# A change to a kernel

A Trainium2 kernel in raw Bass. Each change is traced through the code before it is run; then its result is given, and at the end why.

## The inputs

From the reference program:

~~~python
D_MODEL = 1024
BATCH = 1
SEQ = 256
DEPTH = 1
MIX_WIDTH = D_MODEL
PLE_DIM = 256
DA_WIDTH = MIX_WIDTH // 2
DA_HEADS = 4
DA_V_DIM = DA_WIDTH // DA_HEADS
DA_HEAD_DIM = DA_V_DIM // 2
ROT_DIM = DA_HEAD_DIM // 4
ROPE_THETA = 500000.0
Q_BLOCK = 128
HG_WIDTH = MIX_WIDTH - DA_WIDTH
HG_HEADS = 4
HG_KEY_DIM = HG_WIDTH // HG_HEADS
HG_VAL_DIM = HG_WIDTH // HG_HEADS
CHUNK = 64
D_FF = 2816
CONV_WIDTH = 3
EPS = 1e-6
IN_SPLIT_SIZES = (
    DA_HEADS * 2 * DA_HEAD_DIM,
    DA_HEADS * 2 * DA_HEAD_DIM,
    DA_HEADS * DA_V_DIM,
    HG_HEADS * HG_KEY_DIM,
    HG_HEADS * HG_KEY_DIM,
    HG_HEADS * HG_KEY_DIM,
    HG_HEADS * HG_VAL_DIM,
    HG_HEADS * HG_VAL_DIM,
)
IN_COLS = sum(IN_SPLIT_SIZES)
IN_SPLIT_POINTS = tuple(int(c) for c in np.cumsum(IN_SPLIT_SIZES)[:-1])
HEAD_DIM = 64
FOX_HEADS = 8
DSA_HEADS = 8
IDX_HEADS = 8
IDX_DIM = 32
TOPK_MAX = 256
ROPE_FRACTION = 4
N_SUBLAYERS = 3
NORM_EPS = 1e-6
FOX_WIDTH = FOX_HEADS * HEAD_DIM
def setup_inputs(seed=0):
    out = dict(first_inputs(seed))
    for name, value in second_inputs(seed + 1).items():
        if name != "x":
            out[name + "_2"] = value
    return out
def setup_inputs(seed=0):
    import zlib
    import numpy as np
    out = dict(_drawn_inputs(seed))
    spreads = {}
    factors = {'lam_q1': 8.0,
     'lam_k2': 2.871,
     'hg_lb_gamma': 3.599,
     'hg_norm_g': 2.838,
     'ffn_conv_b': 5.91,
     'norm_ple_g': 7.328,
     'ada_b_2': 3.561,
     'norm_g_2': 4.03,
     'fox_f_bias_2': 64.0,
     'fox_qk_g_2': 8.0,
     'dsa_qk_g_2': 8.0}
    for name, (base, spread) in spreads.items():
        noise = np.random.default_rng([zlib.crc32(name.encode()), seed]).standard_normal(out[name].shape)
        drawn = base * np.exp(spread * noise) if base else spread * noise
        out[name] = jnp.asarray(drawn.astype(out[name].dtype))
    for name, factor in factors.items():
        out[name] = (out[name] * factor).astype(out[name].dtype)
    return out
~~~

## The kernel

This version passes the check below. Parts that the changes do not touch are left out, as marked.

~~~python
from contextlib import ExitStack
import numpy as np
import concourse.bass as bass
from concourse import mybir
ALU = mybir.AluOpType
ACT = mybir.ActivationFunctionType
F32 = mybir.dt.float32
F32R = mybir.dt.float32r
I32 = mybir.dt.int32
AXX = mybir.AxisListType.X
P = 128
S = 256
TT = S // P
D = 1024
# ... lines 15 to 20 stand in the diff
TOPK = S // 4
LAMBDA_INIT = 0.2
THETA = 500000.0
IN1, OUT1, FFN1, PLE, PGATE = 0, 16, 20, 53, 54
FFN2, IN2, BRANCH, OUT2, FFN3, CHUNKS = 58, 91, 110, 114, 118, 151
RING = 3
# ... lines 27 to 37 left out
ROWS_B = [("ada_b", 72), ("norm_g", 24), ("c", 8), ("gamma", 16), ("foxg", 2), ("dsag", 2)]
# ... lines 39 to 45 left out
COL_B, NROW_B = offsets(ROWS_B)
# ... lines 47 to 78 left out
def two_blocks(nc, A, out):
    with ExitStack() as ctx:
# ... lines 81 to 85 left out
        def sem(name):
            if name not in sems:
                sems[name] = ctx.enter_context(nc.semaphore(name))
            return sems[name]
        raw = [sb(f"raw{r}", [2048]) for r in range(RING)]
        whi = [sb(f"whi{r}", [2048], F32R) for r in range(RING)]
        wlo = [sb(f"wlo{r}", [2048], F32R) for r in range(RING)]
        adacc = sb("adacc", [512])
        xT = sb("xT", [KT, S])
        hh = sb("hh", [KT, S], F32R)
        hl = sb("hl", [KT, S], F32R)
# ... lines 97 to 103 left out
        colsB = sb("colsB", [NROW_B])
        modT = sb("modT", [72])
# ... lines 106 to 109 left out
        ones = sb("ones", [P])
# ... lines 111 to 118 left out
        def region():
            at = [0]
            def take(*shape):
                n = int(np.prod(shape))
                v = scr[:, at[0]:at[0] + n]
                at[0] += n
                assert at[0] <= SCR, at[0]
                if len(shape) == 2:
                    return v.rearrange("p (a b) -> p a b", b=shape[1])
                if len(shape) == 3:
                    return v.rearrange("p (a b c) -> p a b c", b=shape[1], c=shape[2])
                if len(shape) == 4:
                    return v.rearrange("p (a b c d) -> p a b c d", b=shape[1], c=shape[2], d=shape[3])
                return v
            return take
        psA = ps("psA", [4, 512])
        psX = ps("psX", [4, 512])
        psW = psX[:, 0:3, :]
        psS = psX[:, 3, :]
# ... lines 138 to 145 left out
        def colB(name, k=0, n=1):
            return colsB[:, COL_B[name] + k:COL_B[name] + k + n]
        eps, zero, one, nlam = (small[:, i:i + 1] for i in range(4))
        halfpi = small[:, 4:5]
# ... lines 150 to 153 left out
        condT = small[:, 32:40]
        ffb = small[0:8, 40:41]
        gmx, gex = small[:, 41:49], small[:, 48:64]
        take = region()
# ... lines 158 to 164 left out
        take = region()
# ... lines 166 to 172 left out
        AT = lf.rearrange("p (t h) s -> p t h s", t=TT)
# ... lines 174 to 180 left out
        hn_sq = at_qk[0].rearrange("p (h s) -> p h s", h=8)[:, 0:4]
        hn_rt = at_qk[0].rearrange("p (h s) -> p h s", h=8)[:, 4:8]
        hn_of = at_qk[1].rearrange("p (h s) -> p h s", h=8)[:, 0:4]
# ... lines 184 to 190 stand in the diff
        dkT, ikT, iqT = take(S), take(S), take(2, S)
        dvt2, iwt = take(TT, 64), take(TT, 8)
        gaS, gbS = take(KT, S), take(KT, S)
        Fc = take(S)
        m_sq, m_rt, m_xn = take(512), take(512), take(512)
        m_p = [take(384) for _ in range(2)]
        m_w = [take(384) for _ in range(2)]
# ... lines 198 to 205 left out
        def chunk_src(w, c0, cols=256):
            return w.rearrange("(k p) n -> p k n", p=P)[:, :, c0:c0 + cols]
        def kview(buf, k):
            return buf[:, :].rearrange("p (k n) -> p k n", k=k)
        sp_, pe_ = nc.sync, nc.tensor
        @block.sync
        def _(sp):
            def load(b, srcs, i=0):
                if b >= RING:
                    sp.wait_ge(sem("lo_ready"), b - 2 + 3 * i)
                for n, (dst, src) in enumerate(srcs):
                    sp.dma_start(dst, src).then_inc(sem(f"raw{b % 3}"), 16)
# ... lines 218 to 225 stand in the diff
            sp.dma_start(con[:, :], A["consts"]).then_inc(sem("con_loaded"), 16)
            n = 0
            rows = {
                "conv_w": A["ffn_conv_w"][0].rearrange("j (k p) -> (j k) p", p=P),
                "conv_b": A["ffn_conv_b"][0].rearrange("(k p) -> k p", p=P),
                "norm_mix": A["norm_mix_g"][0].rearrange("(k p) -> k p", p=P),
                "norm_ffn": A["norm_ffn_g"][0].rearrange("(k p) -> k p", p=P),
# ... lines 233 to 240 left out
            for table, at, dst in ((ROWS_A, COL_A, rowsA), (ROWS_B, COL_B, rowsB)):
                for name, cnt in table:
                    if name in rows:
                        sp.dma_start(dst[at[name]:at[name] + cnt, :], rows[name]).then_inc(small_load, 16)
            for name, key in (("foxg", "fox_qk_g_2"), ("dsag", "dsa_qk_g_2")):
                a = COL_B[name]
                for half in range(2):
                    sp.dma_start(rowsB[a:a + 2, 64 * half:64 * half + 64], A[key][0]).then_inc(small_load, 16)
            load(0, cols(0, A["w_in"][0], IN1_COLS[0][1]))
            sp.dma_start(posi[:, 0, :].bitcast(I32), A["positions"][0].partition_broadcast(P)).then_inc(sem("pos_loaded"), 16)
            for j in (1, 2):
                sp.dma_start(posi[:, j, :].bitcast(I32), A["positions_2"][0].partition_broadcast(P)).then_inc(sem("pos_loaded"), 16)
            for j, name in enumerate(("lam_q1", "lam_k1", "lam_q2", "lam_k2")):
                sp.dma_start(lamr[:, j, :], A[name][0].partition_broadcast(P)).then_inc(sem("pos_loaded"), 16)
            sp.dma_start(ffb, A["fox_f_bias_2"].rearrange("a h -> h a")).then_inc(sem("pos_loaded"), 16)
            load(1, cols(1, A["w_in"][0], IN1_COLS[1][1]))
            sp.dma_start(ptok, A["p"][0, 0].rearrange("(t p) d -> p t d", p=P)).then_inc(sem("p_loaded"), 16)
            for j in range(2, 16):
# ... lines 259 to 309 stand in the diff
                if what == "misc":
                    load(n, [(kview(raw[n % 3], KT)[:, :, at:at + w], chunk_src(wi, c, w)) for at, c, w in MISC[c0]])
                else:
                    load(n, cols(n, wi, c0))
            for j in range(4):
                w = A["w_br_fox_2" if j % 2 == 0 else "w_br_dsa_2"][0]
                load(BRANCH + j, [(kview(raw[(BRANCH + j) % 3], 4), chunk_src(w, 512 * (j // 2), 512))])
# ... lines 317 to 320 left out
            for t in range(TT):
                sp.wait_ge(sem("out_ready"), t + 1)
                sp.dma_start(o_v[:, t, :], xtok[:, t, :]).then_inc(sem("stored"), 16)
            sp.wait_ge(sem("stored"), 32)
        def raw_count(b, i=0):
            extra = sum(len(MISC[m]) - 1 for m in range(2) if b >= IN2 + 6 + m and (b - IN2 - 6 - m) % 3 == 0)
            return 16 * (b // 3 + 1 + extra) + 16 * i
        @block.scalar
        def _(act):
            a_ = nc.scalar
            def hi(b, i=0):
                if b >= CHUNKS:
                    return
                act.wait_ge(sem(f"raw{b % 3}"), raw_count(b, i))
                if b >= RING:
                    act.wait_ge(sem("wt_used"), b - 2 + 3 * i)
                a_.copy(whi[b % 3][:, :], raw[b % 3][:, :]).then_inc(sem("hi_ready"), 1)
            def norm(m, need, p, shift):
                act.wait_ge(sem("x_ready"), need)
                for half in range(2):
                    v = slice(4 * half, 4 * half + 4)
                    a_.activation(nb[:, v, :], xT[:, v, :], ACT.Square).then_inc(sem("sq_ready"), 1)
                act.wait_ge(sem("mean_ready"), m + 1)
                a_.activation(rootv[:, :], psS[:, 0:S], ACT.Sqrt, bias=eps).then_inc(sem("root_ready"), 1)
                if p is None:
                    return
                for k in range(KT):
                    act.wait_ge(sem("hs_ready"), KT * p + k + 1)
# ... lines 349 to 357 left out
            a_.copy(pTh[:, :, :], psW[:, 2, :].rearrange("p (k s) -> p k s", k=2)).then_inc(sem("p_hi"), 1)
            act.wait_ge(sem("reduced"), 1)
            a_.activation(trig[:, :, 1, :], red, ACT.Sin).then_inc(sem("act_set"), 1)
            a_.activation(kr, red, ACT.Abs).then_inc(sem("act_set"), 1)
            act.wait_ge(sem("act_set"), 2)
            a_.activation(trig[:, :, 0, :], kr, ACT.Sin, bias=halfpi, scale=-1.0).then_inc(sem("act_set"), 1)
            act.wait_ge(sem("cols_ready"), 1)
            a_.activation(condT, colB("c", 0, 8), ACT.Silu).then_inc(sem("act_set"), 1)
            act.wait_ge(sem("gam_ready"), 1)
            a_.activation(gex, gex, ACT.Exp).then_inc(sem("act_set"), 1)
            act.wait_ge(sem("lam_ready"), 2)
            a_.activation(lamt[:, 2:4], lamt[:, 0:2], ACT.Exp).then_inc(sem("act_set"), 1)
# ... lines 370 to 398 left out
            def head_norm(tag, src, step, o_ready, per_half):
                for half in range(2):
                    act.wait_ge(sem(o_ready), per_half * (half + 1))
                    a_.activation(hn_sq[:, 2 * half:2 * half + 2, :], src(half), ACT.Square).then_inc(sem(f"{tag}_sq"), 1)
# ... lines 403 to 428 left out
            def ffn(b, f, glu):
                def gate(nb_, i, first):
                    hi(nb_ + 2, i)
                    if glu:
                        act.wait_ge(sem("conv_ready"), FSTEP * f + 1 + i + first)
                    else:
                        act.wait_ge(sem("wt_used"), nb_ + 1 + 3 * i)
                    if f > 0 or first:
                        act.wait_ge(sem("actf_ready"), FSTEP * f + i + first)
                    if glu:
                        a_.activation(f_g, f_t, ACT.Gelu).then_inc(sem("ge_ready"), 1)
                    else:
                        a_.activation(f_g, psW[:, 0, :].rearrange("p (a s) -> p a s", a=2), ACT.Silu).then_inc(sem("ge_ready"), 1)
                def down(nb_, i, first):
                    hi(nb_ + 2, i)
                    act.wait_ge(sem("actf_ready"), FSTEP * f + 1 + i + first)
                    act.wait_ge(sem("wt_used"), nb_ + 1 + 3 * i)
                    a_.copy(oh[:, 0:2, :], f_a).then_inc(sem("fhi_ready"), 1)
                gate(b, 0, 0)
# ... lines 448 to 465 stand in the diff
                hi(b + 34)
            norm(1, 6, 1, lambda k: zero)
            a_.preload_act_table(ACT.Gelu)
            ffn(FFN1, 0, True)
            norm(2, 8, 2, lambda k: zero)
            hi(PLE + 2)
            for j in range(4):
                hi(PGATE + j + 2)
                act.wait_ge(sem("wt_used"), PGATE + j + 1)
                if j >= 2:
                    act.wait_ge(sem("x_ready"), 8 + j - 1)
                a_.activation(f_s[:, j % 2, :], psW[:, j % 3, :], ACT.Sigmoid).then_inc(sem("pg_sig"), 1)
# ... lines 478 to 482 left out
            def head_rms(n, width, post=None):
# ... lines 484 to 486 left out
                a_.activation(m_rt[:, 0:width], psS[:, 0:width], ACT.Sqrt, bias=eps).then_inc(sem("m_root"), 1)
            for j, (what, c0) in enumerate(IN2_COLS):
# ... lines 489 to 506 left out
                elif what == "fv":
                    a_.copy(fvt[:, :, c0 - 1024:c0 - 768], two).then_inc(sem("in2_read_act"), 1)
# ... lines 509 to 517 left out
            def softmax_heads(tag, base):
# ... lines 519 to 531 left out
                for c in range(2):
                    act.wait_ge(sem(f"{tag}_pv"), 4 * c + 4)
                    dst = slice(4 * base + 2 * c, 4 * base + 2 * c + 2)
                    a_.copy(oh[:, dst, :], psA[:, 2 + c, :].rearrange("p (a s) -> p a s", a=2)).then_inc(sem(f"{tag}_ohi"), 1)
# ... lines 536 to 545 left out
            for c in range(2):
                hi(BRANCH + 2 * c + 2)
                hi(BRANCH + 2 * c + 3)
                for t in range(2):
                    act.wait_ge(sem("mg_ready"), 2 * c + t + 1)
                    k = 4 * c + 2 * t
                    a_.copy(hh[:, k:k + 2, :], mg).then_inc(sem("mg_hi"), 1)
# ... lines 553 to 562 left out
        def _(dve):
            v_ = nc.vector
            chain = [0, 0, 0]
            def link(ins):
                chain[0] += 1
                ins.then_inc(sem("dve_link"), 1)
                dve.wait_ge(sem("dve_link"), chain[0] + chain[1] * chain[2])
            def lo(b, i=0):
                if b >= CHUNKS:
                    return
                dve.wait_ge(sem("hi_ready"), b + 1 + 3 * i)
                v_.tensor_tensor(wlo[b % 3][:, :], raw[b % 3][:, :], whi[b % 3][:, :].bitcast(F32),
                                 ALU.subtract).then_inc(sem("lo_ready"), 1)
            def norm(m, p, gain, shift):
                dve.wait_ge(sem("root_ready"), m + 1)
                link(v_.reciprocal(rstd[:, :], rootv[:, :]))
                def low(k):
                    dve.wait_ge(sem("hhi_ready"), KT * p + k + 1)
                    v_.scalar_tensor_tensor(hl[:, k, :], nb[:, k, :], shift(k), hh[:, k, :].bitcast(F32),
                                            ALU.add, ALU.subtract).then_inc(sem("hlo_ready"), 1)
                for k in range(KT):
                    dst, s = (nb, "hs_ready") if p is not None else (xT, "x_ready")
                    v_.scalar_tensor_tensor(dst[:, k, :], xT[:, k, :], gain(k), rstd[:, :],
                                            ALU.mult, ALU.mult).then_inc(sem(s), 1)
                    if p is not None and k:
                        low(k - 1)
                if p is not None:
                    low(KT - 1)
            v_.memset(ones1k[:, :], 1.0 / D)
            v_.memset(ones128[:, :], 1.0 / P)
# ... lines 593 to 600 stand in the diff
            v_.tensor_copy(colsB[:, :], psS[:, P:P + NROW_B]).then_inc(sem("cols_ready"), 1)
            dve.wait_ge(sem("x_tr"), 1)
            v_.tensor_copy(xT[:, 0:4, :], accv[:, 0:4, :]).then_inc(sem("x_ready"), 1)
            dve.wait_ge(sem("x_copy"), 1)
            dve.wait_ge(sem("cols_ready"), 1)
            v_.tensor_scalar(subg, colA("subln"), 1.0 - LAMBDA_INIT, None, ALU.mult).then_inc(sem("x_ready"), 1)
# ... lines 607 to 630 left out
            c1 = 6.28125
# ... lines 632 to 637 left out
            for j in range(2):
                v_.tensor_tensor_reduce(lamp[:, j, :], lamr[:, 2 * j, :], lamr[:, 2 * j + 1, :], 1.0, 0.0,
                                        ALU.mult, ALU.add, lamt[:, j:j + 1]).then_inc(sem("lam_ready"), 1)
            dve.wait_ge(sem("act_set"), 5)
# ... lines 642 to 645 left out
            v_.tensor_scalar(omlb, lb, -1.0, 1.0, ALU.mult, ALU.add).then_inc(sem("lb_ready"), 1)
            dve.wait_ge(sem("act_set"), 6)
# ... lines 648 to 677 left out
            def diffs(n):
# ... lines 679 to 689 left out
                B = LEVELS[n - 1]
                H = B // 2
                q, k = (qk[n % 2][:, i, :].rearrange("p (r b s) -> p r b s", r=8, s=B) for i in range(2))
                def rows(x, off):
                    return x.rearrange("p h t s -> p (h t) s")[:, :, off:off + P].rearrange("p r (b s) -> p r b s", s=B)
                f0, f1, b0 = rows(Ef, 0), rows(Ef, 1), rows(Eb, 0)
                nb_ = P // B
# ... lines 697 to 703 left out
            def scaled(n):
# ... lines 705 to 711 left out
                B = LEVELS[n - 1]
# ... lines 713 to 720 left out
            def place(n):
                dve.wait_ge(sem("lev_mm"), n + 1)
                for t in range(TT):
                    src = psA[:, 2 * (n % 2) + t, :].rearrange("p (h s) -> p h s", h=4)
                    if n == 0:
                        dst = AT[:, t, :, P * (1 - t):P * (1 - t) + P]
                    else:
                        dst = AT[:, t, :, P * t:P * t + P]
# ... lines 729 to 798 left out
            for j in range(4):
# ... lines 800 to 802 left out
                v_.tensor_tensor(x, x, psW[:, j % 3, :].rearrange("p (a s) -> p a s", a=2), ALU.add).then_inc(sem("x_ready"), 1)
            gatep = psW[:, 0, :].rearrange("p (a s) -> p a s", a=2)
            upp = psW[:, 1, :].rearrange("p (a s) -> p a s", a=2)
            def conv(f, nb_, i, first):
                dve.wait_ge(sem("wt_used"), nb_ + 1 + 3 * i)
                if first:
                    dve.wait_ge(sem("ge_ready"), FSTEP * f + i + first)
                for t in range(2):
                    def tap(j):
                        if isinstance(i, int):
                            return colsA[:, 22 * j + 2 * (i + first) + t:22 * j + 2 * (i + first) + t + 1]
                        return colsA[:, bass.ds(2 * i + (22 * j + 2 * first + t), 1)]
                    ft = f_t[:, t, :]
                    link(v_.tensor_scalar(ft, gatep[:, t, :], tap(1), tap(3), ALU.mult, ALU.add))
# ... lines 817 to 846 stand in the diff
                if f > 0 or first:
                    dve.wait_ge(sem("flo_ready"), FSTEP * f + i + first)
                v_.tensor_tensor(f_a, f_g, upp, ALU.mult).then_inc(sem("actf_ready"), 1)
            def hidden_lo(f, i, first):
# ... lines 851 to 896 stand in the diff
                        x = xT[:, 4 * c:4 * c + 4, :]
                        v_.tensor_tensor(x, x, accv[:, 4 * c:4 * c + 4, :], ALU.add).then_inc(sem("x_ready"), 1)
                else:
                    for k in range(KT):
# ... lines 901 to 907 stand in the diff
                lo(PGATE + j + 2)
                dve.wait_ge(sem("pg_sig"), j + 1)
                dve.wait_ge(sem("wt_used"), PLE + 1)
                v = slice(2 * j, 2 * j + 2)
# ... lines 912 to 927 stand in the diff
            def normed(n):
                what = IN2_COLS[n][0]
# ... lines 930 to 932 left out
                gain = {"fq": foxg_q, "fk": colB("foxg", 1), "dq": dsag_q, "misc": colB("dsag", 1)}[what]
                dst = {"fq": fqT, "fk": fkT, "dq": dqT}.get(what)
                dst = dkT if dst is None else dst[:, 2 * (n % 2):2 * (n % 2) + 2, :].rearrange("p a s -> p (a s)")
                v_.scalar_tensor_tensor(dst, psW[:, n % 3, 0:w], gain, m_rt[:, 0:w], ALU.mult, ALU.mult).then_inc(sem("in2_read_dve"), 1)
            for j, (what, c0) in enumerate(IN2_COLS):
# ... lines 938 to 940 left out
                if (what, c0) == ("misc", 1):
                    dve.wait_ge(sem("wt_used"), IN2 + j + 1)
                    v_.tensor_scalar(lgs[0][0:8, :], psA[0:8, 0, 0:S], ffb, None, ALU.add).then_inc(sem("ff_x"), 1)
# ... lines 944 to 976 left out
            def out_lo(tag, base):
                for c in range(2):
                    dve.wait_ge(sem(f"{tag}_ohi"), c + 1)
                    dst = slice(4 * base + 2 * c, 4 * base + 2 * c + 2)
# ... lines 981 to 1010 left out
            for c in range(2):
# ... lines 1012 to 1014 left out
                for t in range(2):
# ... lines 1016 to 1020 left out
                    if c or t:
                        dve.wait_ge(sem("mg_hi"), 2 * c + t)
                        dve.wait_ge(sem("mg_lo"), 2 * c + t)
                    v_.tensor_tensor(mg, ga, gb, ALU.add).then_inc(sem("mg_ready"), 1)
                    dve.wait_ge(sem("mg_hi"), 2 * c + t + 1)
                    dve.wait_ge(sem("mg_ready"), 2 * c + t + 1)
                    v_.tensor_tensor(hl[:, k:k + 2, :], mg, hh[:, k:k + 2, :].bitcast(F32),
                                     ALU.subtract).then_inc(sem("mg_lo"), 1)
            for j in range(4):
                lo(OUT2 + j + 2)
                dve.wait_ge(sem("wt_used"), OUT2 + j + 1)
                for t in range(2):
                    k = 2 * j + t
# ... lines 1034 to 1040 stand in the diff
                pe.wait_ge(sem("lo_ready"), b + 1 + 3 * i)
            def mm3(dst, ws, w, xh, xl, start, stop):
                wh, wl = (w(kview(b, ws[1])) for b in (whi[ws[0] % 3], wlo[ws[0] % 3]))
                pe.matmul(dst, wh, xh, start=start, stop=False, skip_group_check=True)
                pe.matmul(dst, wh, xl, start=False, stop=False, skip_group_check=True)
                return pe.matmul(dst, wl, xh, start=False, stop=stop, skip_group_check=True)
# ... lines 1047 to 1051 left out
            def gemm(b, bank, xh, xl, i=0, first=None, done="wt_used"):
                have(b, i)
                for t in range(2):
                    for k in range(KT):
                        if first is not None and t == 0:
                            pe.wait_ge(sem("hlo_ready"), KT * first + k + 1)
                        ins = mm3(bank[:, 256 * t:256 * t + 256], (b, KT), lambda w: w[:, k, P * t:P * t + P],
                                  xh[:, k, :], xl[:, k, :], k == 0, k == KT - 1)
                ins.then_inc(sem(done), 1)
# ... lines 1061 to 1069 left out
                    pe.wait_ge(sem("sq_ready"), 2 * m + k // 4 + 1)
# ... lines 1071 to 1079 left out
            pe.transpose(psS[:, 0:NROW_A], rowsA[0:NROW_A, :], ident[0:NROW_A, 0:NROW_A]).then_inc(sem("ada_sum"), 1)
            pe.transpose(psS[:, P:P + NROW_B], rowsB[0:NROW_B, :], ident[0:NROW_B, 0:NROW_B]).then_inc(sem("cols_tr"), 1)
# ... lines 1082 to 1132 left out
            for n in range(4):
# ... lines 1134 to 1136 left out
                pe.matmul(psW[:, n % 3, :], rotA, x, start=True, stop=True).then_inc(sem("rot1"), 1)
# ... lines 1138 to 1170 left out
            for j in range(4):
                if j == 3:
                    pe.wait_ge(sem("x_ready"), 3)
                gemm(OUT1 + j, psW[:, j % 3, :], oh, ol)
            def down(b, i, f, first):
                have(b, i)
                pe.wait_ge(sem("flo_ready"), FSTEP * f + i + first)
                for o in range(KT):
# ... lines 1179 to 1193 stand in the diff
                for a in range(4):
# ... lines 1195 to 1223 stand in the diff
                for k in range(2):
                    ins = mm3(accv[:, o, :], (PLE, 2), lambda w: w[:, k, P * o:P * o + P], pTh[:, k, :], pTl[:, k, :],
                              o % 2 == 0 and k == 0, k == 1)
            ins.then_inc(sem("wt_used"), 1)
            mean(2)
            for j in range(4):
# ... lines 1230 to 1237 stand in the diff
                pe.wait_ge(sem("m_sq"), n + 1)
                if n:
                    pe.wait_ge(sem("m_root"), n)
                pe.matmul(psS[:, 0:w], mean64, m_sq[:, 0:w], start=True, stop=True).then_inc(sem("m_mean"), 1)
            for j, (what, c0) in enumerate(IN2_COLS):
# ... lines 1243 to 1281 left out
            def softmax_heads(tag, score, v_of, prev):
# ... lines 1283 to 1289 left out
                for h in range(8):
# ... lines 1291 to 1302 left out
                    rows = slice(64 * (h % 2), 64 * (h % 2) + 64)
                    t = h // 2
                    dst = psA[rows, 2 + t // 2, 256 * (t % 2):256 * (t % 2) + 256]
# ... lines 1306 to 1308 left out
            def fox_score(h, bank):
                r = slice(64 * (h % 2), 64 * (h % 2) + 64)
                for qt in range(2):
                    w = P * (qt + 1)
                    dst = bank[:, P * qt:P * qt + w]
# ... lines 1314 to 1344 left out
            for j in range(4):
                b, c, br = BRANCH + j, j // 2, j % 2
                have(b)
                if c:
                    pe.wait_ge(sem("mg_lo"), 2)
# ... lines 1350 to 1354 left out
                ins.then_inc(sem("wt_used"), 1)
            pe.wait_ge(sem("mg_lo"), 4)
            for j in range(4):
# ... lines 1358 to 1364 stand in the diff
                    ins = pe.transpose(psA[:, 2 * t + k // 4, P * (k % 4):P * (k % 4) + P],
                                       xT[:, k, P * t:P * t + P], ident)
                ins.then_inc(sem("out_tr"), 1)
_NAMES = ["x", "p", "positions", "norm_mix_g", "w_in", "lam_q1", "lam_k1", "lam_q2", "lam_k2", "da_subln_g",
          "hg_lb_gamma", "hg_norm_g", "w_out", "norm_ffn_g", "w_ffn_gate", "w_ffn_up", "ffn_conv_w", "ffn_conv_b",
          "w_ffn_down", "norm_ple_g", "w_ple", "w_ple_gate", "final_norm_g", "c_2", "positions_2", "ada_w_2",
# ... lines 1371 to 1387 left out
~~~

## The check

Each version is built for the chip and then run in the instruction-level simulator with its race detector on. The run must end, and the outputs must be finite and agree with the reference within bounds. A version can fail by a data race, a semaphore race, a deadlock, NaN or inf, wrong values, a read of memory that it has not written, or a refusal by the build. The simulator fills memory that was never written with NaN and refuses most reads of bytes that still belong to an earlier tile.

## Change 1, to the kernel above

~~~diff
--- before.py
+++ after.py
@@ -15,6 +15,8 @@
 KT = D // P
 FF = 2816
 FSTEP = FF // 256
+ADA_UNITS = 14
+ADA_GROUPS = (9 * D - 256 * ADA_UNITS) // 512
 EPS = 1e-6
 BIG = -1e30
 PICKED = -3e38
@@ -184,7 +186,7 @@
         take = region()
         f_t, f_g, f_a = take(2, S), take(2, S), take(2, S)
         f_s = take(2, 512)
-        adar = [take(4, 512) for _ in range(2)]
+        adar = [take(2048) for _ in range(2)]
         take = region()
         fqT, fkT, dqT = take(4, S), take(4, S), take(4, S)
         fvt = take(TT, 512)
@@ -218,8 +220,11 @@
             def cols(b, w, c0):
                 return [(kview(raw[b % 3], KT), chunk_src(w, c0))]
             def rows2(b, w, r0):
-                return [(kview(raw[b % 3], 2), w[bass.ds(r0, 256), :].rearrange("(k p) n -> p k n", p=P))]
+                rows = slice(r0, r0 + 256) if isinstance(r0, int) else bass.ds(r0, 256)
+                return [(kview(raw[b % 3], 2), w[rows, :].rearrange("(k p) n -> p k n", p=P))]
             def coldyn(b, w, c0):
+                if isinstance(c0, int):
+                    return cols(b, w, c0)
                 return [(kview(raw[b % 3], KT), w.rearrange("(k p) n -> p k n", p=P)[:, :, bass.ds(c0, 256)])]
             small_load = sem("small_loaded")
             sp.dma_start(xtok, A["x"][0].rearrange("(t p) d -> p t d", p=P)).then_inc(sem("x_loaded"), 16)
@@ -259,51 +264,65 @@
                 load(j, cols(j, A["w_in"][0], IN1_COLS[j][1]))
             for j in range(4):
                 load(OUT1 + j, cols(OUT1 + j, A["w_out"][0], 256 * j))
-            def ada(g, r, first=False):
-                if not first:
-                    sp.wait_ge(sem("ada_used"), 2 * g + r)
-                sp.dma_start(adar[r][:, :, :], A["ada_w_2"][0].rearrange("(k p) n -> p k n", p=P)[
-                    :, 4 * r:4 * r + 4, bass.ds(512 * g, 512)]).then_inc(sem(f"ada{r}_loaded"), 16)
-            def ffn(b, w1, w3, w2, ada0):
-                if ada0 == 0:
-                    sp.wait_ge(sem("x_ready"), 3)
-                    ada(0, 0, True)
+            adaw = A["ada_w_2"][0].rearrange("(k p) n -> p k n", p=P)
+            def ada_unit(u):
+                if not (isinstance(u, int) and u == 0):
+                    sp.wait_ge(sem("ada0_used"), u)
+                c0 = 256 * u if isinstance(u, int) else bass.ds(256 * u, 256)
+                src = adaw[:, :, 256 * u:256 * u + 256] if isinstance(u, int) else adaw[:, :, c0]
+                sp.dma_start(kview(adar[0], KT), src).then_inc(sem("ada0_loaded"), 16)
+            def ada_group(g, r):
+                if r == 0:
+                    sp.wait_ge(sem("ada0_used"), ADA_UNITS + g)
+                elif not (isinstance(g, int) and g == 0):
+                    sp.wait_ge(sem("ada1_used"), g)
+                c0 = 256 * ADA_UNITS + 512 * g
+                src = adaw[:, 4 * r:4 * r + 4, c0:c0 + 512] if isinstance(g, int) else adaw[:, 4 * r:4 * r + 4, bass.ds(c0, 512)]
+                sp.dma_start(kview(adar[r], 4), src).then_inc(sem(f"ada{r}_loaded"), 16)
+            def ffn(b, w1, w3, w2, ada):
                 load(b, cols(b, w1, 0))
                 load(b + 1, cols(b + 1, w3, 0))
-                with sp.Fori(0, 9) as i:
-                    load(b + 2, coldyn(b + 2, w1, 256 * i + 256), i)
-                    if ada0 is not None:
-                        ada(ada0 + i, 1)
-                    load(b + 3, coldyn(b + 3, w3, 256 * i + 256), i)
-                    load(b + 4, rows2(b + 4, w2, 256 * i), i)
-                    if ada0 is not None:
-                        ada(ada0 + 1 + i, 0)
-                last = FSTEP - 1
-                load(b + 29, cols(b + 29, w1, 256 * last))
-                load(b + 30, cols(b + 30, w3, 256 * last))
-                load(b + 31, [(kview(raw[(b + 31) % 3], 2), w2[256 * last - 256:256 * last, :].rearrange("(k p) n -> p k n", p=P))])
-                load(b + 32, [(kview(raw[(b + 32) % 3], 2), w2[256 * last:256 * last + 256, :].rearrange("(k p) n -> p k n", p=P))])
-            ffn(FFN1, A["w_ffn_gate"][0], A["w_ffn_up"][0], A["w_ffn_down"][0], 0)
+                if ada:
+                    ada(0, 0)
+                def step(i):
+                    for n, chunk in enumerate((coldyn(b + 2, w1, 256 * i + 256), coldyn(b + 3, w3, 256 * i + 256),
+                                               rows2(b + 4, w2, 256 * i))):
+                        load(b + 2 + n, chunk, i)
+                        if ada:
+                            ada(i, n + 1)
+                if ada:
+                    step(0)
+                    step(1)
+                with sp.Fori(2 if ada else 0, FSTEP - 2) as i:
+                    step(i)
+                step(FSTEP - 2)
+                load(b + 32, rows2(b + 32, w2, 256 * (FSTEP - 1)))
+            sp.wait_ge(sem("x_ready"), 3)
+            def units(i, n):
+                if n == 2 and not (isinstance(i, int) and i < 2):
+                    ada_unit(i - 1)
+            def groups(i, n):
+                if isinstance(i, int) and i == 0:
+                    if n < 3:
+                        ada_unit(11 + n)
+                    else:
+                        ada_group(0, 0)
+                elif n == 2 and not (isinstance(i, int) and i == 1):
+                    ada_group(i - 1, 0)
+                    ada_group(i - 1, 1)
+            ada_unit(0)
+            ffn(FFN1, A["w_ffn_gate"][0], A["w_ffn_up"][0], A["w_ffn_down"][0], units)
             load(PLE, [(kview(raw[PLE % 3], 2), A["w_ple"][0].rearrange("(k p) n -> p k n", p=P))])
+            ada_unit(9)
             for j in range(4):
                 load(PGATE + j, cols(PGATE + j, A["w_ple_gate"][0], 256 * j))
-            w1, w3, w2 = (A[f"ffn1_{w}_2"][0] for w in ("w1", "w3", "w2"))
-            b = FFN2
-            load(b, cols(b, w1, 0))
-            load(b + 1, cols(b + 1, w3, 0))
-            with sp.Fori(0, 8) as i:
-                load(b + 2, coldyn(b + 2, w1, 256 * i + 256), i)
-                ada(9 + i, 1)
-                load(b + 3, coldyn(b + 3, w3, 256 * i + 256), i)
-                load(b + 4, rows2(b + 4, w2, 256 * i), i)
-                ada(10 + i, 0)
-            for i in (8, 9):
-                load(b + 2 + 3 * i, cols(b + 2 + 3 * i, w1, 256 * (i + 1)))
-                if i == 8:
-                    ada(17, 1)
-                load(b + 3 + 3 * i, cols(b + 3 + 3 * i, w3, 256 * (i + 1)))
-                load(b + 4 + 3 * i, [(kview(raw[(b + 4 + 3 * i) % 3], 2), w2[256 * i:256 * i + 256, :].rearrange("(k p) n -> p k n", p=P))])
-            load(b + 32, [(kview(raw[(b + 32) % 3], 2), w2[2560:2816, :].rearrange("(k p) n -> p k n", p=P))])
+                if j == 2:
+                    ada_unit(10)
+            ada_group(0, 1)
+            ffn(FFN2, *(A[f"ffn1_{w}_2"][0] for w in ("w1", "w3", "w2")), groups)
+            for g in (9, 10):
+                ada_group(g, 0)
+                ada_group(g, 1)
             wi = A["w_in_2"][0]
             for j, (what, c0) in enumerate(IN2_COLS):
                 n = IN2 + j
@@ -448,18 +467,10 @@
                 hi(b + 3)
                 act.wait_ge(sem("actf_ready"), FSTEP * f + 1)
                 a_.copy(oh[:, 0:2, :], f_a).then_inc(sem("fhi_ready"), 1)
-                loops = [(9, 0)] if f != 1 else [(8, 0), (1, 8)]
-                for cnt, i0 in loops:
-                    bb = b + 2 + 3 * i0
-                    if cnt > 1:
-                        with act.Fori(0, cnt) as i:
-                            gate(bb, i, i0 + 1)
-                            hi(bb + 3, i)
-                            down(bb + 2, i, i0 + 1)
-                    else:
-                        gate(bb, 0, i0 + 1)
-                        hi(bb + 3)
-                        down(bb + 2, 0, i0 + 1)
+                with act.Fori(0, FSTEP - 2) as i:
+                    gate(b + 2, i, 1)
+                    hi(b + 5, i)
+                    down(b + 4, i, 1)
                 gate(b + 29, 0, 10)
                 hi(b + 32)
                 down(b + 31, 0, 10)
@@ -593,8 +604,8 @@
             v_.memset(ones[:, :], 1.0)
             v_.memset(zero, 0.0)
             v_.memset(zeros[:, :], 0.0)
-            v_.memset(one, 1.0).then_inc(sem("ada_used"), 1)
-            v_.memset(halfpi, float(np.pi / 2)).then_inc(sem("mod_ready"), 1)
+            v_.memset(one, 1.0)
+            v_.memset(halfpi, float(np.pi / 2))
             v_.memset(eps, EPS).then_inc(sem("small_set"), 1)
             dve.wait_ge(sem("cols_tr"), 1)
             v_.tensor_copy(colsA[:, :], psS[:, 0:NROW_A])
@@ -817,30 +828,41 @@
                     link(v_.scalar_tensor_tensor(ft[:, 1:S], gatep[:, t, 0:S - 1], tap(0), ft[:, 1:S], ALU.mult, ALU.add))
                     ins = v_.scalar_tensor_tensor(ft[:, 0:S - 1], gatep[:, t, 1:S], tap(2), ft[:, 0:S - 1], ALU.mult, ALU.add)
                 ins.then_inc(sem("conv_ready"), 1)
+            def ada_unit(u):
+                dve.wait_ge(sem("ada0_loaded"), 16 * u + 16)
+                if isinstance(u, int) and u == 0:
+                    dve.wait_ge(sem("act_set"), 4)
+                dve.wait_ge(sem("ada_sum"), u + 1)
+                w = kview(adar[0], KT)
+                for k in range(KT):
+                    if k == 0:
+                        ins = v_.tensor_scalar(adacc[:, 0:256], w[:, k, :], condT[:, k:k + 1], None, ALU.mult)
+                    else:
+                        ins = v_.scalar_tensor_tensor(adacc[:, 0:256], w[:, k, :], condT[:, k:k + 1], adacc[:, 0:256],
+                                                      ALU.mult, ALU.add)
+                    if k < KT - 1:
+                        link(ins)
+                ins.then_inc(sem("ada0_used"), 1)
             def ada_part(g, r):
-                if isinstance(g, int) and g == 0:
-                    dve.wait_ge(sem("act_set"), 4)
-                dve.wait_ge(sem(f"ada{r}_loaded"), 16 * g + 16)
-                if r == 0 and not (isinstance(g, int) and g == 0):
-                    dve.wait_ge(sem("ada_sum"), g + 1)
+                if r == 0:
+                    dve.wait_ge(sem("ada0_loaded"), 16 * (g + ADA_UNITS) + 16)
+                    dve.wait_ge(sem("ada_sum"), g + ADA_UNITS + 1)
+                else:
+                    dve.wait_ge(sem("ada1_loaded"), 16 * g + 16)
+                    dve.wait_ge(sem("ada0_used"), g + ADA_UNITS + 1)
+                w = kview(adar[r], 4)
                 for k in range(4):
-                    kk = 4 * r + k
-                    if kk == 0:
-                        ins = v_.tensor_scalar(adacc[:, :], adar[r][:, k, :], condT[:, kk:kk + 1], None, ALU.mult)
+                    c = condT[:, 4 * r + k:4 * r + k + 1]
+                    if r == 0 and k == 0:
+                        ins = v_.tensor_scalar(adacc[:, :], w[:, k, :], c, None, ALU.mult)
                     else:
-                        ins = v_.scalar_tensor_tensor(adacc[:, :], adar[r][:, k, :], condT[:, kk:kk + 1], adacc[:, :],
-                                                      ALU.mult, ALU.add)
+                        ins = v_.scalar_tensor_tensor(adacc[:, :], w[:, k, :], c, adacc[:, :], ALU.mult, ALU.add)
                     if k < 3:
                         link(ins)
-                ins.then_inc(sem("ada_used"), 1)
-                dve.wait_ge(sem("ada_used"), 2 * g + r + 2)
-            def ada_out(g):
-                dve.wait_ge(sem("ada_sum"), g + 2)
-                if isinstance(g, int):
-                    dst, b = modT[:, 4 * g:4 * g + 4], colB("ada_b", 4 * g, 4)
-                else:
-                    dst, b = modT[:, bass.ds(4 * g, 4)], colsB[:, bass.ds(4 * g + COL_B["ada_b"], 4)]
-                v_.tensor_tensor(dst, psS[:, 256:260], b, ALU.add).then_inc(sem("mod_ready"), 1)
+                ins.then_inc(sem(f"ada{r}_used"), 1)
+            def modulation(pieces, c0, c1):
+                dve.wait_ge(sem("ada_sum"), pieces + 1)
+                link(v_.tensor_tensor(modT[:, c0:c1], psS[:, 256 + c0:256 + c1], colB("ada_b", c0, c1 - c0), ALU.add))
             def hidden(f, nb_, i, first):
                 dve.wait_ge(sem("wt_used"), nb_ + 1 + 3 * i)
                 dve.wait_ge(sem("ge_ready"), FSTEP * f + 1 + i + first)
@@ -851,46 +873,39 @@
                 dve.wait_ge(sem("fhi_ready"), FSTEP * f + 1 + i + first)
                 dve.wait_ge(sem("actf_ready"), FSTEP * f + 1 + i + first)
                 v_.tensor_tensor(ol[:, 0:2, :], f_a, oh[:, 0:2, :].bitcast(F32), ALU.subtract).then_inc(sem("flo_ready"), 1)
-            def step(f, nb_, i, first, ada):
-                lo(nb_ + 2, i)
+            def step(f, b, i):
+                lo(b + 4, i)
                 if f == 0:
-                    conv(f, nb_, i, first)
-                if ada is not None:
-                    ada_part(ada + i, 0)
-                lo(nb_ + 3, i)
-                hidden(f, nb_ + 1, i, first)
-                if ada is not None:
-                    ada_part(ada + i, 1)
-                lo(nb_ + 4, i)
-                hidden_lo(f, i, first)
-                if ada is not None:
-                    ada_out(ada + i)
-            def ffn(b, f, ada, gate):
+                    conv(f, b + 2, i, 1)
+                if f == 1:
+                    ada_part(i, 0)
+                lo(b + 5, i)
+                hidden(f, b + 3, i, 1)
+                if f == 0:
+                    ada_unit(i)
+                if f == 1:
+                    ada_part(i, 1)
+                lo(b + 6, i)
+                hidden_lo(f, i, 1)
+            def ffn(b, f, gate):
                 lo(b + 2)
                 if f == 0:
                     conv(f, b, 0, 0)
                 lo(b + 3)
                 hidden(f, b + 1, 0, 0)
                 hidden_lo(f, 0, 0)
-                before = chain[0]
-                chain[1] = (4 if f == 0 else 0) + (6 if ada is not None else 0)
-                loops = [(9, 0)] if f != 1 else [(8, 0), (1, 8)]
-                for cnt, i0 in loops:
-                    bb = b + 2 + 3 * i0
-                    g = None if ada is None else ada + i0
-                    start = chain[0]
-                    if cnt > 1:
-                        with dve.Fori(0, cnt) as i:
-                            chain[2] = i
-                            step(f, bb, i, i0 + 1, g)
-                        assert chain[0] - start == chain[1], (chain[0] - start, chain[1])
-                        chain[0] = start + chain[1] * cnt
-                        chain[2] = 0
-                    else:
-                        step(f, bb, 0, i0 + 1, g)
-                step(f, b + 29, 0, 10, None)
+                links, start = [11, 6, 0][f], chain[0]
+                chain[1] = links
+                with dve.Fori(0, FSTEP - 2) as i:
+                    chain[2] = i
+                    step(f, b, i)
+                assert chain[0] - start == links, (chain[0] - start, links)
+                chain[0], chain[1], chain[2] = start + links * (FSTEP - 2), 0, 0
+                step(f, b, FSTEP - 2)
+                if f == 1:
+                    ada_part(10, 0)
+                    ada_part(10, 1)
                 lo(b + 34)
-                chain[1] = 0
                 dve.wait_ge(sem("wt_used"), b + 33)
                 if gate is None:
                     for c in range(2):
@@ -901,7 +916,7 @@
                         v_.scalar_tensor_tensor(xT[:, k, :], accv[:, k, :], gate(k), xT[:, k, :], ALU.mult,
                                                 ALU.add).then_inc(sem("x_ready"), 1)
             norm(1, 1, lambda k: colA("norm_ffn", k), lambda k: zero)
-            ffn(FFN1, 0, 0, None)
+            ffn(FFN1, 0, None)
             norm(2, 2, lambda k: colA("norm_ple", k), lambda k: zero)
             lo(PLE + 2)
             for j in range(4):
@@ -912,16 +927,18 @@
                 sg = f_s[:, j % 2, :].rearrange("p (a s) -> p a s", a=2)
                 link(v_.tensor_tensor(sg, sg, accv[:, v, :], ALU.mult))
                 v_.tensor_tensor(xT[:, v, :], xT[:, v, :], sg, ALU.add).then_inc(sem("x_ready"), 1)
+                ada_unit(10 + j)
             norm(3, None, lambda k: colA("final", k), None)
             def gains(s):
-                dve.wait_ge(sem("mod_ready"), 19 if s else 10)
                 v_.scalar_tensor_tensor(gain2[:, 8 * s:8 * s + 8], modT[:, 24 * s + 8:24 * s + 16], 1.0,
                                         colB("norm_g", 8 * s, 8), ALU.add, ALU.mult)
                 gate = modT[:, 24 * s + 16:24 * s + 24]
                 link(v_.tensor_scalar(gate, gate, 1.0 if s == 1 else 0.5, None, ALU.mult))
+            modulation(ADA_UNITS, 0, 2 * ADA_UNITS)
             gains(0)
             norm(4, 3, lambda k: gain2[:, k:k + 1], lambda k: modT[:, k:k + 1])
-            ffn(FFN2, 1, 9, lambda k: modT[:, 16 + k:17 + k])
+            ffn(FFN2, 1, lambda k: modT[:, 16 + k:17 + k])
+            modulation(ADA_UNITS + ADA_GROUPS, 2 * ADA_UNITS, 72)
             gains(1)
             gains(2)
             norm(5, 4, lambda k: gain2[:, 8 + k:9 + k], lambda k: modT[:, 24 + k:25 + k])
@@ -1034,7 +1051,7 @@
                     v_.scalar_tensor_tensor(xT[:, k, :], psW[:, j % 3, 256 * t:256 * t + 256], modT[:, 40 + k:41 + k],
                                             xT[:, k, :], ALU.mult, ALU.add).then_inc(sem("x_ready"), 1)
             norm(6, 5, lambda k: gain2[:, 16 + k:17 + k], lambda k: modT[:, 48 + k:49 + k])
-            ffn(FFN3, 2, None, lambda k: modT[:, 64 + k:65 + k])
+            ffn(FFN3, 2, lambda k: modT[:, 64 + k:65 + k])
         @block.tensor
         def _(pe):
             def have(b, i=0):
@@ -1179,15 +1196,15 @@
                     for k in range(2):
                         ins = mm3(accv[:, o, :], (b, 2), lambda w: w[:, k, P * o:P * o + P], oh[:, k, :], ol[:, k, :], False, False)
                 ins.then_inc(sem("wt_used"), 1)
-            def ada_sums(g):
-                pe.wait_ge(sem("ada_used"), 2 * g + 3)
-                if not (isinstance(g, int) and g == 0):
-                    pe.wait_ge(sem("mod_ready"), g + 1)
-                for k in range(4):
-                    ins = pe.matmul(psS[:, 256 + k:257 + k], adacc[:, P * k:P * k + P], ones[:, 0:1], start=True, stop=True,
+            def ada_sums(sem_used, u, n):
+                pe.wait_ge(sem(sem_used), (u if sem_used == "ada0_used" else u - ADA_UNITS) + 1)
+                c0 = 256 + (2 * u if n == 2 else 4 * u - 2 * ADA_UNITS)
+                for k in range(n):
+                    dst = psS[:, c0 + k:c0 + k + 1] if isinstance(u, int) else psS[:, bass.ds(c0 + k, 1)]
+                    ins = pe.matmul(dst, adacc[:, P * k:P * k + P], ones[:, 0:1], start=True, stop=True,
                                     skip_group_check=True)
                 ins.then_inc(sem("ada_sum"), 1)
-            def ffn(b, f, norm_m, p, ada, acc_free):
+            def ffn(b, f, norm_m, p, acc_free):
                 mean(norm_m)
                 pe.wait_ge(sem(acc_free[0]), acc_free[1])
                 pe.wait_ge(sem("small_set"), 1)
@@ -1195,29 +1212,23 @@
                     pe.matmul(psA[:, a, :], zeros[:, :], zeros[:, 0:1].broadcast_to([P, 512]), start=True, stop=False, skip_group_check=True)
                 gemm(b, psW[:, 0, :], hh, hl, first=p)
                 gemm(b + 1, psW[:, 1, :], hh, hl)
-                def step(bb, i, first, g):
+                def step(i):
+                    pe.wait_ge(sem("ge_ready" if f else "conv_ready"), FSTEP * f + i + 1)
+                    gemm(b + 2, psW[:, 0, :], hh, hl, i)
+                    pe.wait_ge(sem("actf_ready"), FSTEP * f + i + 1)
+                    gemm(b + 3, psW[:, 1, :], hh, hl, i)
+                    down(b + 4, i, f, 1)
                     if f == 0:
-                        pe.wait_ge(sem("conv_ready"), FSTEP * f + i + first)
-                    else:
-                        pe.wait_ge(sem("ge_ready"), FSTEP * f + i + first)
-                    gemm(bb, psW[:, 0, :], hh, hl, i)
-                    pe.wait_ge(sem("actf_ready"), FSTEP * f + i + first)
-                    gemm(bb + 1, psW[:, 1, :], hh, hl, i)
-                    down(bb + 2, i, f, first)
-                    if g is not None:
-                        ada_sums(g + i)
-                loops = [(9, 0)] if f != 1 else [(8, 0), (1, 8)]
-                for cnt, i0 in loops:
-                    bb = b + 2 + 3 * i0
-                    g = None if ada is None else ada + i0
-                    if cnt > 1:
-                        with pe.Fori(0, cnt) as i:
-                            step(bb, i, i0 + 1, g)
-                    else:
-                        step(bb, 0, i0 + 1, g)
-                step(b + 29, 0, 10, None)
+                        ada_sums("ada0_used", i, 2)
+                    if f == 1:
+                        ada_sums("ada1_used", i + ADA_UNITS, 4)
+                with pe.Fori(0, FSTEP - 2) as i:
+                    step(i)
+                step(FSTEP - 2)
                 down(b + 32, 0, f, 11)
-            ffn(FFN1, 0, 1, 1, 0, ("da_of", 2))
+                if f == 1:
+                    ada_sums("ada1_used", 10 + ADA_UNITS, 4)
+            ffn(FFN1, 0, 1, 1, ("da_of", 2))
             pe.wait_ge(sem("x_ready"), 8)
             have(PLE)
             for o in range(KT):
@@ -1230,8 +1241,11 @@
                 if j == 3:
                     pe.wait_ge(sem("pg_sig"), 1)
                 gemm(PGATE + j, psW[:, j % 3, :], hh, hl, first=2 if j == 0 else None)
+                if j:
+                    ada_sums("ada0_used", 9 + j, 2)
+            ada_sums("ada0_used", 13, 2)
             mean(3)
-            ffn(FFN2, 1, 4, 3, 9, ("x_ready", 12))
+            ffn(FFN2, 1, 4, 3, ("x_ready", 12))
             mean(5)
             def head_mean(n):
                 w = 256 if IN2_COLS[n][0] == "misc" else 512
@@ -1358,7 +1372,7 @@
                 if j == 3:
                     pe.wait_ge(sem("x_ready"), 30)
                 gemm(OUT2 + j, psW[:, j % 3, :], hh, hl)
-            ffn(FFN3, 2, 6, 5, None, ("mg_lo", 4))
+            ffn(FFN3, 2, 6, 5, ("mg_lo", 4))
             pe.wait_ge(sem("x_ready"), 44)
             for t in range(TT):
                 for k in range(KT):
~~~

### Trace

1. Hunks in order.
 - Constants: ADA_UNITS = 14, ADA_GROUPS = (9216 − 3584)/512 = 11.
 - `adar` becomes two flat 2048-float buffers, same bytes.
 - sync: `rows2`/`coldyn` accept ints; `ada_unit` and `ada_group` replace `ada`, using ada0_loaded, ada1_loaded, ada0_used, ada1_used; the ffn loops are rerolled.
 - scalar: one loop of 9 for every ffn.
 - vector: the initial increments of ada_used and mod_ready are dropped; `ada_unit`, `ada_part`, `modulation`, `step` and `ffn` are new; gains lose the mod_ready wait.
 - tensor: `ada_sums` writes psS columns 256.. per piece; calls are moved.

2. Coverage. Units 0..13 give columns 0..3583, that is modT 0..27. Groups 0..10 cover 3584 + 512·11 = 9216, modT 28..71. In `ada_sums`, a unit's c0 = 256 + 2u; a group with u = g + 14 has c0 = 256 + 4u − 28 = 256 + 4g + 28. At g = 0 that is 284 = 256 + 28, and the last is 256 + 68..71 = 327. psS has 512 columns, so all fit.

3. Sync order, FFN1. `ada_unit(0)` comes first. `units(i, n)` acts at n == 2 for i ≥ 2 with unit i − 1. Trip i = 2 loads unit 1, i = 8 unit 7, and the Fori from 2 to 9 (exclusive) covers i = 2..8. `step(9)` loads unit 8. Then unit 9 follows PLE, unit 10 comes at j == 2, and FFN2's `groups(0, n)` for n = 0, 1, 2 gives units 11, 12, 13, with group(0, 0) at n = 3. `ada_group(0, 1)` precedes that.
 `ffn` calls `ada(0, 0)` before the steps: units(0, 0) does nothing, groups(0, 0) loads 11. Steps pass n + 1 = 1, 2, 3. All 14 units are issued in order.

4. FFN2 groups: i = 1 does nothing; i = 2 at n = 2 loads groups(1, 0), (1, 1); i = 9 loads group 8; then 9 and 10. All eleven are issued for both r.

5. Vector order. FFN1 Fori 0..8 does units 0..8, `step(9)` unit 9, PGATE j = 0..3 units 10..13. FFN2 loop: parts 0..8, step(9) part 9, then part 10. Complete. Tensor: FFN1 steps 0..9 sum 0..9; PGATE j = 1, 2, 3 sum 10, 11, 12, then 13; FFN2 steps sum 14..23, then 24. Complete.

6. Counts. ada0_used: unit u raises it to u + 1; group g part 0 raises it to 15 + g. `ada_part` r = 1 waits `g + ADA_UNITS + 1`, met by its own part 0. ada1_used: group g raises it to g + 1. `ada_sums` for a group waits u − 14 + 1 = g + 1; for a unit, u + 1. ada_sum: the increment on the rowsA transpose, `...then_inc(sem("ada_sum"), 1)`, makes 1, so `u + 1` on the vector side for u = 0 is met; after sum u it is u + 2. Unit u waits ada_sum ≥ u + 1, which is sum u − 1 done, so adacc is free. Group g waits g + 15, which is sum 13 + g done. `modulation(14)` waits 15: all 14 unit sums. `modulation(25)` waits 26: all.

7. DMA reuse. Unit u waits `ada0_used ≥ u`, so unit u − 1 has been consumed. Group r = 0 waits 14 + g; r = 1 waits ada1_used ≥ g. Only one DMA per slot is in flight, so 16·u + 16 means landed. Group 0 of r = 1 is issued without a wait on adar[1], first use in this design. The region overlays other scr contents, so is its first write ordered? Sync passes `x_ready ≥ 3` before FFN1 and is in order, and the old first write of adar[1] rested on the same wait plus ring waits. By PGATE, lo_ready waits are far later than that. FFN1's f_t to f_s do not overlap adar. Closed by `sp.wait_ge(sem("x_ready"), 3)`.

8. Can sync's blocking waits deadlock? FFN1 trip i at n = 2 (after chunk b + 3 of step i) waits ada0_used ≥ i − 1, unit i − 2, done in vector step i − 2. Vector step i − 2 needs at most `lo(b + 6, i − 2)`, which comes after the unit, and before it `lo(b + 5, i − 2)`, i.e. chunk b + 2 of step i − 1, and hidden. Those chunks are already issued. `load(b + 3, i)` itself waits on lo of three earlier, chunk b + 3 of step i − 1 = lo(b + 6, i − 2), later than the unit. No cycle.
 Vector unit i at step i needs the load of unit i, issued in sync step i + 1 after chunk b + 3 of i + 1. That chunk waits lo_ready of chunk b + 3 of step i = `lo(b + 6, i)`. Vector runs `ada_unit(i)` before `lo(b + 6, i)`. Does this form a cycle?

9. Count the load index. `load(b, srcs, i)` waits `lo_ready ≥ b − 2 + 3i`, meaning lo of chunk b − 3 + 3i is done (lo index c makes c + 1). Load of chunk b + 3 at step i + 1 is chunk b + 6 + 3i; it waits for lo of b + 3 + 3i. Vector's `lo(b + 4, i)` is chunk b + 4 + 3i, `lo(b + 5, i)` b + 5 + 3i, `lo(b + 6, i)` b + 6 + 3i. So step 8's identification was one ring turn off: lo(b + 6, i) converts chunk b + 3 of step i + 1 itself, and the load needs only lo(b + 3 + 3i), done in step i − 1. No cycle: unit i arrives after chunk b + 6 + 3i, which needs nothing later than vector step i − 1. Its own wait, ada0_used ≥ i, is unit i − 1, also done.

10. FFN1 end. Vector `step(9)` needs unit 9, issued after load(FFN1 + 32 = 52) and load(PLE = 53). Load 53 waits lo(50); in vector step 9, lo(b + 4, 9) = 20 + 31 = chunk 51 and lo(b + 5, 9) = 52. Lo 50 is done in step 8. Good. Unit 10 is needed at PGATE j = 0's end; issued after load(PGATE + 2 = 56), which waits lo(53). Vector step 9 ends with lo(b + 6, 9) = 53, and `lo(b + 34)` = 54. Good; lo(56) is at PGATE j = 0 start. Unit 11 at j = 1: issued after load 57 (needs lo 54), `ada_group(0, 1)` (no wait), loads 58, 59? `ffn` issues load(b), load(b + 1) before `ada(0, 0)`: chunk 59 waits lo(56), done at j = 0 (`lo(PGATE + j + 2)`). Unit 11's wait is ada0_used ≥ 11, unit 10, j = 0. Good.
 Unit 12: groups(0, 1) after load 60, which waits lo(57), done at j = 1 start. Unit 13: after load 61, lo(58), at j = 2. Good. Group(0, 0) follows load 62, lo(59), j = 3, and waits ada0_used ≥ 14.

11. FFN2. Vector `ada_part(i, 0)` sits after lo(b + 4, i) and before lo(b + 5, i). Group i is issued in sync step i + 1 after chunk b + 6 + 3i, needing lo(b + 3 + 3i): lo(b + 6, i − 1), done. Part r = 0 waits ada0_used ≥ 14 + i, part r = 1 ada1_used ≥ i: both done in step i − 1. Part 9's group comes after load(b + 32) = 90, needing lo(87); vector step 9's first lo is 58 + 4 + 27 = 89. Good. Group 10 (r = 0) waits ada0_used ≥ 24, from part 9's first half, group 10 (r = 1) ada1_used ≥ 10. Loads after it, IN2 = 91, wait lo(88). Vector lo(91), `lo(b + 5, 9)`, comes after part(9, 0) and before part(9, 1). Sync must issue ada_group(10, 1) before load 91, and that waits ada1_used ≥ 10, which is `ada_part(9, 1)` done. But vector reaches `ada_part(9, 1)` only after `lo(b + 5, 9)`, which waits hi_ready ≥ 92 on chunk index 58 + 5 + 27 = 90. The index is 90, not 91, so that lo needs chunk 90, issued before. lo(b + 6, 9) = 91 follows part(9, 1). By then group 10 r = 0 was released by part(9, 0), r = 1 by part(9, 1). No cycle.

12. Scalar side: `hi` order could block hi 90. gate(b + 29) calls hi(b + 31), then hi(b + 32) = 90, which needs raw 90 and wt_used for chunk 87; fine. Tensor: `down(b + 4, 9)` before sums of 9; vector part 10 r = 0 waits ada_sum ≥ 25, sum 23, in PE step 9, after `down(b + 31)`, which needs flo_ready from `hidden_lo` in vector step 8. That precedes part 10. PE's down(b + 32) needs lo(90), done. Good.
 PE at FFN1: sum i follows down(i), which waits flo_ready for the hidden_lo of vector step i − 1, before unit i. Unit i + 1 waits sum i. In vector step i + 1, conv and hidden come first; PE's gemms of step i + 1 follow sum i, fed by unit i. No cycle. PGATE: PE at j waits unit 9 + j, produced at vector j − 1's end, which needs gemm j − 1 and sum 8 + j, both earlier on PE.

13. Link counts: f = 0 has conv 4 plus unit 7 = 11; f = 1 has 3 + 3 = 6. r = 1's first op follows a wait on part 0. `chain[1]` stays nonzero with chain[2] = 0 only as the product, and both are reset. Fine.

14. psS sharing. Columns 256..327 now persist through FFN1, PGATE and the means. Norm means write psS[:, 0:S], start=True clears bits only, not data, and the sums are single start=True matmuls. But do other psS writers touch 256..? `head_mean` does psS[:, 0:w] with w = 512, after modulation(25), since IN2 norms come later. Bank collisions: vector `modulation(14)` reads psS after ada_sum 15, while PE could run `mean(3)` next, which is on psS bank 3. `ada_sums(13)` is followed by mean(3).

15. mean(3) waits sq_ready for norm 3's squares, from xT. Scalar's norm of final/ada waits x_ready; norm(3) comes on vector before modulation, then xT updates, then mean for FFN2 (ffn's `mean(4)`), whose squares need norm(3)'s x_ready, issued before modulation in vector. mean(4) may therefore write psS columns 0..255 while `modulation` reads 256..283 of the same bank. Does anything order them? PE's mean(4) needs x_ready ≥ 20 via squares; vector's last norm(3) op incs it, then immediately modulation runs. Scalar must do two Square activations of 1024 elements (about 1 µs each) first; mean's first matmul waits only the first Square. Modulation of 28 columns takes a fraction of that, but no wait orders it. Is the race detector byte based or bank based? Columns are disjoint (0..255 against 256..283), so bytes do not race; timing keeps them apart by about 1 µs. The old `ada_out` read psS with only ada_sum ordering as well, with gemms going to other banks.
 The second: `modulation(25)` precedes gains and norm(5), but follows xT updates with x_ready; mean(5) on PE waits squares of half of xT. Same slack. Between ada_sum 24 and it, scalar Sqrt reads of psS are long past.

16. Dynamic operands: `psS[:, bass.ds(c0 + k, 1)]` as a matmul destination with a register offset, c0 = 256 + 2u. fp32 element, 4-byte aligned, one bank. `bass.ds` on modT existed before; on a PE output it is new. `4 * u − 2 * ADA_UNITS` with u = i + 14 is affine. `adaw[:, :, bass.ds(256 * u, 256)]` with u = i − 1, affine. Sync wait values `ADA_UNITS + g` with registers match earlier styles such as `2 * g + r`. `isinstance(i, int) and i < 2` guards the comparison, and Fori from 2 is a new start only.

17. `condT` is guarded by act_set ≥ 4 when u is the int 0, but in the loop i = 0 is a register, so `if isinstance(u, int) and u == 0` never fires. Old FFN1 had g = ada + i, also a register. Vector earlier runs `dve.wait_ge(sem("act_set"), 5)` and 6 before, so condT is covered.

18. Weighing. Counts, slots and order all close; no certain failure is found. The riskiest access is `modulation` reading psS 256..283 near `mean(4)` in the same bank, ordered by no printed line and separated by disjoint columns and the Square latency; next is the register-offset matmul output. A pass is forecast, with a bank conflict as the main alternative.

Verdict before the run: it passes the check (chance of passing: 71 in 100).

### Result

The version failed with a data race.

~~~text
PsumBankConflict: PSUM bank conflict (core 0): PE WRITE(psX) and the earlier DVE READ(psX) both use PSUM bank 7, partitions 0-31, and nothing orders them: the earlier instruction is DVE instruction #542 and engine PE is only synchronized with DVE instructions through #541.
Prior Instruction I-2088 : DVE TensorTensor wait:S[ada_sum]>=15 out=[dt.float32@modT_set:[[72, 128], [1, 28]]] in=[dt.float32@psX_set+1792:[[2048, 128], [1, 28]], dt.float32@colsB_set:[[124, 128], [1, 28]]] op=AluOpType.add  update:S[dve_link]++1
Current Instruction I-4953 :  PE Matmult wait:S[sq_ready]>=9 out=[dt.float32@psX_set+1536:[[2048, 128], [1, 256]]] in=[dt.float32@nb_set:[[2048, 128], [1, 256]], dt.float32@ones1k_set:[[128, 128], [1, 128]]] start_tensor_calc=True stop_tensor_calc=False tile_size=(128, 128) tile_position=(0, 0) 
~~~

## Trying a fix

Step 15 found this fault and left it to timing. DVE #542 is `modulation(ADA_UNITS, 0, 2 * ADA_UNITS)`, waiting `ada_sum` >= 15; the PE write waiting `sq_ready` >= 9 is `mean(4)`, on the same bank 7. The repair must make PE wait for each modulation's completion, before `mean(4)` and likewise before `mean(5)`.

~~~diff
--- before.py
+++ after.py
@@ -863,5 +863,7 @@
             def modulation(pieces, c0, c1):
                 dve.wait_ge(sem("ada_sum"), pieces + 1)
-                link(v_.tensor_tensor(modT[:, c0:c1], psS[:, 256 + c0:256 + c1], colB("ada_b", c0, c1 - c0), ALU.add))
+                v_.tensor_tensor(modT[:, c0:c1], psS[:, 256 + c0:256 + c1], colB("ada_b", c0, c1 - c0),
+                                 ALU.add).then_inc(sem("mod_read"), 1)
+                dve.wait_ge(sem("mod_read"), 2 if c0 else 1)
             def hidden(f, nb_, i, first):
                 dve.wait_ge(sem("wt_used"), nb_ + 1 + 3 * i)
@@ -1246,5 +1248,7 @@
             ada_sums("ada0_used", 13, 2)
             mean(3)
+            pe.wait_ge(sem("mod_read"), 1)
             ffn(FFN2, 1, 4, 3, ("x_ready", 12))
+            pe.wait_ge(sem("mod_read"), 2)
             mean(5)
             def head_mean(n):
~~~

Each modulation now raises `mod_read` on completion, and PE passes 1 before `mean(4)` and 2 before `mean(5)`, so both bank reads are ordered. The vector wait keeps the order that `link` gave `gains`. The first increment needs only `mean(3)` and unit sums, the second only FFN2's finished products and sums, so no cycle appears. The second increment follows `ada_sum` 26, hence PE's first wait. A hidden fault in FFN2's new group loop remains the main risk. Chance of passing: 86 in 100.

The patched version deadlocked.

~~~text
DeadlockException: Deadlock detected!
simulate(): machine quiescent with 43 timeline(s) still parked — deadlock:
  core 0 I-1289: parked on SemWait { wait: SyncWait { sync_type: semaphore, id: 187, ant_name: Some("out_tr"), wait_mode: sem_ge_imm, wait_value: Some(1), wait_reg: None }, receive_overhead_ns: 8 }
  core 0 I-1291: parked on DeviceAcquire { device: Engine { engine: Activation, component: WAIT_STAGE }, role: OTHER, parts: DeviceParts { mask: 65535, mode: 0 } }
  core 0 I-2880: parked on SemWait { wait: SyncWait { sync_type: semaphore, id: 119, ant_name: Some("hi_ready"), wait_mode: sem_ge_imm, wait_value: Some(152), wait_reg: None }, receive_overhead_ns: 7 }
  core 0 I-2882: parked on DeviceAcquire { device: Engine { engine: DVE, component: WAIT_STAGE }, role: OTHER, parts: DeviceParts { mask: 65535, mode: 0 } }
[cut]
~~~

### A second try, on top of the first

The first fault is gone and one that it hid now shows: PE writes past `mean(4)`, and the run reaches the end of FFN3. I-2880 waits `hi_ready` >= 152, which is `lo` for chunk 151. `CHUNKS` is 151, so the last chunk is 150. The change's `step(f, b, FSTEP - 2)` calls `lo(b + 6, i)` with b = 118 and i = 9: the guard compares 124 with 151, while the wait counts 124 + 1 + 27 = 152. The old `step(f, b + 29, 0, 10, None)` passed 151 itself and was skipped, as the scalar side's `hi` in `down(b + 31, 0, 10)` still is. DVE never reaches the output work, hence the park on `out_tr`. The list is cut. The guard must count 3 * i when i is an int; mending `lo` covers every caller.

~~~diff
--- before.py
+++ after.py
@@ -580,5 +580,5 @@
                 dve.wait_ge(sem("dve_link"), chain[0] + chain[1] * chain[2])
             def lo(b, i=0):
-                if b >= CHUNKS:
+                if b + (3 * i if isinstance(i, int) else 0) >= CHUNKS:
                     return
                 dve.wait_ge(sem("hi_ready"), b + 1 + 3 * i)
~~~

Only FFN3's `lo(b + 6, 9)` changes: 124 + 27 = 151 is now skipped. Its `lo(b + 5, 9)` is chunk 150 and still runs, giving the `lo_ready` 151 that `down(b + 32)` needs. FFN1 and FFN2 reach only 53 and 91, and Fori calls never exceed 148. The sync loads end at 150 and the scalar guard sees 151. What remains is the unseen tail after FFN3 and the final value comparison, for instance of the new modulation columns. Chance of passing: 91 in 100.

The patched version passed the check.

The pass confirms both repairs together: bank 7 is ordered by `mod_read`, and `lo` skips chunk 151. The version was not run on a chip. The patch cures both faults and gives up only the overlap of each modulation with the next mean. No run isolated the second wait, before `mean(5)`. The 53 and 91 of the second try are the chunks of `lo(b + 6, 9)`; the later `lo(b + 34)` reaches 54 and 92, also below 151. `hi` still tests only its base, but passes 151 itself.

## Why change 1 failed

The rule is on the PSUM page of the Trainium skill: engines conflict per bank and 32-partition quadrant, even on disjoint columns. What released `mean(4)` was the `x_ready` increments of `norm(3)`, all issued before the modulation's read. The body of `mean` and the scalar call for norm 4 are left out above; the message bears this out, since it puts PE's order at DVE #541, one instruction before the read.

On a chip an overlap would raise `PSUM_COLLISION` and spoil data. Two engines must overlap in time for that; the Square puts a gap between them. Whether they would meet was not run.

Before the change, each `ada_out` preceded the xT updates that feed the next mean, and PE waited on `mod_ready`.

The second fault has its own rule: a wait for at least a count hangs when the increments that can still come do not reach it. A bound test must therefore see the same chunk index that the wait counts, wherever that index can reach the bound. The unrolled tail used to fold that index into the base, with i = 0; calling it as `step(f, b, FSTEP - 2)` moved the 27 into `3 * i`, out of the guard's sight.

The trace in hindsight. Step 15 named the exact pair and the `mean(5)` twin, then set both aside on "Columns are disjoint" and a gap of about 1 µs. A latency is not an order. Its comparison with `ada_out` was also false: the removed `pe.wait_ge(sem("mod_ready"), g + 1)` was an order beyond `ada_sum`. Step 14's remark that PE could run `mean(3)` during that read is false too: DVE's `norm(3)` waits `root_ready`, which follows `mean(3)`, and the modulation comes after it.

Steps 10 to 12 put numbers to the chunks from FFN1 to the end of FFN2 only. FFN3 was not visited, though its last step is where the chunks run out. The second run hung there, so step 18's "Counts, slots and order all close" was false. The bank conflict had stopped the first run before that point. The patched version mends both.

Step 11 also has a slip that changes nothing: for chunk 90, `lo(b + 5, 9)` waits `hi_ready` ≥ 91, not 92.

To carry over. When a read of a PSUM bank is moved past the increments that release another engine's write to that bank, look for a wait covering the read itself, whatever the columns. When a loop's index moves from the base into `i`, recheck bound tests that look only at the base.
